# A change to a kernel

A Trainium2 kernel in raw Bass. Each change is traced through the code before it is run; then its result is given, and at the end why.

## The inputs

From the reference program:

~~~python
D_MODEL = 1024
BATCH = 1
SEQ = 512
DEPTH = 2
GRID_W = 64
CTX_LEN = 256
EPS = 1e-6
N_MOD = 6
HY_WIDTH = 512
HY_ORDER = 2
HY_BANDS = 16
HY_EMB = 1 + 2 * HY_BANDS
HY_FFN = 64
SHORT_K = 3
HY_FAST_DECAY = 0.3
HY_SLOW_DECAY = 1.5
HY_TARGET = 1e-2
MLA_HEADS = 8
QK_NOPE = 64
QK_ROPE = 32
V_DIM = 64
Q_LORA = 384
KV_LORA = 256
ROPE_PAIRS = QK_ROPE // 4
ROPE_BASE = 10000.0
ATTN_SCALE = (QK_NOPE + QK_ROPE) ** -0.5
Q_BLOCK = 128
N_GROUPS = 8
EXP_PER_GROUP = 8
N_EXPERTS = N_GROUPS * EXP_PER_GROUP
TOP_K = 2
D_EXPERT = 256
MOE_BLOCK = 128
HY_COLS = (HY_ORDER + 1) * HY_WIDTH
MLA_END = HY_COLS + Q_LORA + KV_LORA + QK_ROPE
IN_COLS = MLA_END + 2 * D_MODEL
kernel_name = "hyena_mla_hier_moe_dit_trunk"
~~~

The reference program's inputs, by name, type and shape:

~~~text
x: float32 [1, 512, 1024]
c: float32 [1, 1024]
ctx: float32 [1, 256, 1024]
c_ctx: float32 [1024]
w_ada: float32 [2, 1024, 6144]
b_ada: float32 [2, 6144]
norm1_g: float32 [2, 1024]
w_in: float32 [2, 1024, 4256]
q_norm_g: float32 [2, 384]
kv_norm_g: float32 [2, 256]
w_uq: float32 [2, 384, 768]
w_ukv: float32 [2, 256, 1024]
sc_w: float32 [2, 3, 1536]
sc_b: float32 [2, 1536]
flt_w1: float32 [2, 33, 64]
flt_b1: float32 [2, 64]
flt_freq: float32 [2, 64]
flt_w2: float32 [2, 64, 64]
flt_b2: float32 [2, 64]
flt_w3: float32 [2, 64, 2048]
flt_bias: float32 [2, 2, 512]
w_hy_o: float32 [2, 512, 1024]
w_mla_o: float32 [2, 512, 1024]
w_out: float32 [2, 1024, 1024]
norm2_g: float32 [2, 1024]
w_router_g: float32 [2, 1024, 8]
b_router_g: float32 [2, 8]
w_router_e: float32 [2, 1024, 64]
b_router_e: float32 [2, 64]
w_gate_e: float32 [2, 64, 1024, 256]
w_up_e: float32 [2, 64, 1024, 256]
w_down_e: float32 [2, 64, 256, 1024]
final_g: float32 [1024]
~~~

## The kernel

This version passes the check below. Parts that the changes do not touch are left out, as marked.

~~~python
import math
from contextlib import ExitStack, contextmanager
import concourse.bass as bass
from concourse import mybir
import numpy as np
F32 = mybir.dt.float32
I32 = mybir.dt.int32
ACT = mybir.ActivationFunctionType
ALU = mybir.AluOpType
AX = mybir.AxisListType
P = 128
D = 1024
KC = D // P
SEQ, CTX = 512, 256
TOK = SEQ + CTX
XT, CT = SEQ // P, CTX // P
TT = TOK // P
DEPTH = 2
EPS = 1e-6
N_MOD = 6
GRID_W = 64
HW = 512
HC = HW // P
BANDS, EMB, FFN = 16, 33, 64
# ... lines 25 to 44 left out
def layout_constants():
# ... lines 46 to 49 left out
    for name, n in (("x", SEQ), ("c", CTX)):
# ... lines 51 to 58 left out
        for tag, m in (("fc", fwd_c), ("fs", fwd_s), ("ic", inv_c), ("is", inv_s)):
# ... lines 60 to 66 left out
    rows = SEQ // GRID_W
    r, col = np.meshgrid(np.arange(rows), np.arange(GRID_W), indexing="ij")
# ... lines 69 to 72 left out
    rope = np.zeros((P, SEQ), f)
# ... lines 74 to 79 left out
    out["triu"] = np.triu(np.ones((P, P), f), 1)
# ... lines 81 to 87 left out
def stage(nc, name, signals, buffers=()):
    with ExitStack() as ctx:
        mine = {n: ctx.enter_context(nc.sbuf_tensor(f"{name}_{n}", shape, dt[0] if dt else F32))
                for n, shape, *dt in buffers}
        sems = {n: nc.alloc_semaphore(f"{name}_{n}") for n in signals}
        with nc.Block() as block:
            yield block, {**mine, **sems}
        nc.clear_and_free_semaphores(list(sems.values()))
        nc.all_engine_barrier()
class Chain:
    def __init__(self, eng, sem, start=0):
        self.eng, self.sem, self.n = eng, sem, start
    def __call__(self, ins):
        self.n = self.n + 1
        ins.then_inc(self.sem, 1)
        self.eng.wait_ge(self.sem, self.n)
def refined_rsqrt(nc, link, root, var, tmp):
    link(nc.vector.reciprocal(root, root))
    link(nc.vector.tensor_tensor(tmp, root, root, ALU.mult))
    link(nc.vector.scalar_tensor_tensor(tmp, tmp, -0.5, var, ALU.mult, ALU.mult))
    link(nc.vector.scalar_tensor_tensor(root, tmp, 1.5, root, ALU.add, ALU.mult))
# ... lines 109 to 115 stand in the diff
            sp.dma_start(m.ident[:], consts["ident"]).then_inc(s["consts_in"], 16)
            sp.dma_start(m.ones[:], consts["ones"]).then_inc(s["consts_in"], 16)
            for l in range(DEPTH):
                for at, n, src in rows_l[l]:
                    sp.dma_start(s["rows"][at:at + n, l], src).then_inc(s["rows_in"], 16)
            for at, n, src in rows_g:
                sp.dma_start(s["rows"][at:at + n, DEPTH], src).then_inc(s["rows_in"], 16)
            for t in range(TT):
                src = x[0, t * P:(t + 1) * P] if t < XT else ctx[0, (t - XT) * P:(t - XT + 1) * P]
                sp.dma_start(s["tok"][:, t], src).then_inc(s["tokens_in"], 16)
        @block.tensor
        def _(pe):
            pe.wait_ge(s["consts_in"], 32)
            pe.wait_ge(s["rows_in"], 16 * (sum(len(r) for r in rows_l) + len(rows_g)))
            for l in range(DEPTH + 1):
                n = R_ALL if l < DEPTH else RG_ALL
                last = nc.tensor.transpose(m.ps[:, 7, l * P:l * P + n], s["rows"][0:n, l], m.ident[0:n, 0:n])
            last.then_inc(s["pe_done"], 1)
            pe.wait_ge(s["tokens_in"], 16 * TT)
            for t in range(TT):
                for half in range(2):
                    n = 2 * t + half
                    if n >= 4:
                        pe.wait_ge(s["evac"], n - 3)
                    for c in range(4):
                        k = half * 4 + c
                        last = nc.tensor.transpose(m.ps[:, n % 4, c * P:(c + 1) * P], s["tok"][:, t, k * P:(k + 1) * P],
                                                   m.ident[:])
# ... lines 144 to 149 stand in the diff
                nc.vector.tensor_copy(m.resid[:, half * 4:half * 4 + 4, t * P:(t + 1) * P],
                                      m.ps[:, n % 4].rearrange("p (c t) -> p c t", c=4)).then_inc(s["evac"], 1)
        @block.scalar
        def _(act):
            act.wait_ge(s["pe_done"], 1)
            for l in range(DEPTH):
# ... lines 156 to 162 stand in the diff
ROUND = 1.5 * 2.0 ** 23
PI_BELOW = 3.1415925
def transfer_planes(t):
    return 2 * ((SEQ, CTX)[t] // P) + 1
def prepare_stage(nc, m, a, consts, dram):
    RING, COLS = 3, 512
    per = COLS // P
    BLOCKS = N_MOD * D // COLS
    sets = [(l, t) for l in range(DEPTH) for t, _, _ in spans(l < DEPTH - 1)]
    items = [(i, l, t, o) for i, (l, t) in enumerate(sets) for o in range(2)]
    NI = len(items)
# ... lines 174 to 193 stand in the diff
                eng.wait_ge(s["mod_done"], g + 1)
        @block.sync
        def _(sp):
# ... lines 197 to 212 stand in the diff
        def _(pe):
# ... lines 214 to 224 stand in the diff
                ada_wait(pe, EACH * (k - 1) - 1)
                for q in range(2 * J + 1):
                    if q < 2 * J:
# ... lines 228 to 234 stand in the diff
                        pe.wait_ge(s["sq_done"], 2 * before[k] + q)
                        if q == 1 and k:
                            pe.wait_ge(s["var_done"], k)
                            pe.wait_ge(s["fix_done"], k - 1) if k > 1 else None
                        nc.tensor.matmul(m.ps[:, 2 + e], m.ones[:], sq[:, (q - 1) % 2], start=j == 0,
                                         stop=j == J - 1).then_inc(s["sum_done"], 1)
            def transform(k):
                i, l, t, o = items[k]
                J, fc, fs = tiles[k], s[f"fc{t}"], s[f"fs{t}"]
                pe.wait_ge(s["fd_done"], 2 * k + 2)
                for j in range(J):
                    unit = before[k] + j
                    if unit >= 2:
# ... lines 248 to 255 stand in the diff
                    if j == 0:
# ... lines 257 to 280 stand in the diff
                J = tiles[k]
                for q in range(2 * J):
                    e, j = divmod(q, J)
                    act.wait_ge(s["f_done"], 2 * before[k] + q + 1)
                    if 2 * before[k] + q >= 2:
                        act.wait_ge(s["sum_done"], 2 * before[k] + q - 1)
                    nc.scalar.activation(sq[:, q % 2], f[:, k % 2, e, j], ACT.Square).then_inc(s["sq_done"], 1)
                act.wait_ge(s["var_done"], k + 1)
                nc.scalar.activation(rn[:], var[:], ACT.Sqrt).then_inc(s["root_done"], 1)
            def store(k):
                i, l, t, o = items[k]
                J = tiles[k]
                for j in range(J):
                    unit = before[k] + j
                    b, r = 4 + 2 * (unit % 2), unit % 3
                    act.wait_ge(s["unit_done"], unit + 1)
                    if unit >= 3:
                        act.wait_ge(hd[r], 16 * (unit // 3))
                    if j == 0:
                        if k:
                            act.wait_ge(s["c0_out"], 16 * k)
                        nc.scalar.activation(s["c0"][:], m.ps[:, b], ACT.Copy)
                    nc.scalar.activation(out[:, r, 0], m.ps[:, b], ACT.Copy)
                    nc.scalar.activation(out[:, r, 1], m.ps[:, b + 1], ACT.Copy).then_inc(s["h_done"], 1)
                    act.wait_ge(s["h_done"], unit + 1)
                    if j == 0:
                        act.wait_ge(s["nyq_done"], k + 1)
                        nc.scalar.activation(s["c0"][0:1], m.ps[0:1, 2], ACT.Copy)
                        nc.scalar.mul(out[0:1, r, 1], out[0:1, r, 1], 0.0).then_inc(s["fix_done"], 1)
# ... lines 310 to 324 stand in the diff
        @block.vector
        def _(dve):
# ... lines 327 to 333 stand in the diff
                    last = nc.vector.tensor_tensor(m.mod[:, l, t, at:at + per], got[:, t], m.cols[:, l, R_ADA + at:R_ADA + at + per], ALU.add)
                last.then_inc(s["mod_done"], 1)
            def decayed(k):
                i, l, t, o = items[k]
                J = tiles[k]
                if k >= 2:
                    dve.wait_ge(s["unit_done"], before[k - 1])
                    dve.wait_ge(s["nyq_done"], k - 1)
                for q in range(2 * J):
                    e, j = divmod(q, J)
# ... lines 344 to 349 stand in the diff
                nc.vector.tensor_scalar_add(var[:], m.ps[:, 2:4], EPS).then_inc(s["var_done"], 1)
                dve.wait_ge(s["root_done"], k + 1)
                refined_rsqrt(nc, link, rn[:], var[:], sq[:])
                for e in range(2):
                    for j in range(J):
# ... lines 355 to 377 stand in the diff
            for k in range(NI):
                if k + 1 < NI:
                    decayed(k + 1)
                mod(EACH * k)
                mod(EACH * k + 1)
                if k + 1 < NI:
                    normalised(k + 1)
                for g in range(2, EACH):
                    mod(EACH * k + g)
            dve.wait_ge(s["mod_done"], DEPTH * BLOCKS)
            for l in range(DEPTH):
                for t in range(2):
                    for k, (part, row) in enumerate(((1, R_G1), (4, R_G2))):
                        nc.vector.scalar_tensor_tensor(m.gain[:, l, t, k], m.mod[:, l, t, part * KC:(part + 1) * KC],
                                                       1.0, m.cols[:, l, row:row + KC], ALU.add, ALU.mult)
def norm_stage(nc, m, name, out, streams, gains, shifts, prefetch=None):
    n_tok = sum(n for _, _, n in streams)
    with stage(nc, name, ["sq_done", "sum_done", "chain", "root_done", "scaled"],
               [("sq", [P, 2, TOK]), ("rstd", [P, TOK]), ("var", [P, TOK])]) as (block, s):
# ... lines 397 to 400 left out
        def _(act):
            for c in range(KC):
                if c >= 2:
                    act.wait_ge(s["sum_done"], c - 1)
                nc.scalar.activation(s["sq"][:, c % 2, 0:n_tok], m.resid[:, c, 0:n_tok], ACT.Square).then_inc(s["sq_done"], 1)
            act.wait_ge(s["chain"], 1)
            nc.scalar.activation(r, var, ACT.Sqrt).then_inc(s["root_done"], 1)
            for c in range(KC):
                act.wait_ge(s["scaled"], c + 1)
                for t, at, n in streams:
# ... lines 411 to 413 left out
                    else:
                        nc.scalar.activation(o, o, ACT.Identity, scale=gains(t, c), bias=shifts(t, c))
        @block.tensor
        def _(pe):
            for c in range(KC):
                pe.wait_ge(s["sq_done"], c + 1)
                for t, at, n in streams:
                    last = nc.tensor.matmul(m.ps[:, t, 0:n], m.ones[:], s["sq"][:, c % 2, at:at + n],
                                            start=c == 0, stop=c == KC - 1)
                last.then_inc(s["sum_done"], 1)
        @block.vector
        def _(dve):
            link = Chain(dve, s["chain"])
            dve.wait_ge(s["sum_done"], KC)
# ... lines 428 to 434 left out
def hyena_in_stage(nc, m, l, w_in, streams):
# ... lines 436 to 439 left out
    first = {0: 1, 1: SEQ + 3}
    with stage(nc, f"hyin{l}", ["w0", "w1", "w_used", "mm_done", "p_done", "mid_done", "conv_done", "zeroed", "taps",
# ... lines 442 to 444 left out
        src = w_in[l].rearrange("(c p) n -> p c n", p=P)
# ... lines 446 to 448 left out
        def _(sp):
            for g in range(3):
                if g == 2:
                    sp.wait_ge(s["mm_done"], HC)
                sp.dma_start(s["w"][:, g % 2], src[:, :, g * HW:(g + 1) * HW]).then_inc(loaded[g % 2], 16)
# ... lines 454 to 478 left out
        def _(act):
            act.wait_ge(s["zeroed"], 1)
            for i in range(NT):
# ... lines 482 to 487 left out
                dst = s["conv"][:, i % 2] if i < 2 * HC else m.x2[:, i - 2 * HC]
# ... lines 489 to 494 left out
                if 2 <= i <= 2 * HC + 1:
                    k = i - 2
                    act.wait_ge(s["tr_done"], k + 1)
                    dst = m.v if k < HC else m.x1
# ... lines 499 to 506 left out
        def _(dve):
            nc.vector.memset(s["p"][:], 0.0).then_inc(s["zeroed"], 1)
            for i in range(NT):
                dst = s["conv"][:, i % 2] if i < 2 * HC else m.x2[:, i - 2 * HC]
# ... lines 511 to 522 left out
def conv_stage(nc, m, l, t, consts, dram):
    n, at, tag = (SEQ, 0, "x") if t == 0 else (CTX, SEQ, "c")
    J = n // P
    tok0 = at // P
    planes = transfer_planes(t)
    sems = ["fc_in", "fs_in", "inv_in", "h0_in", "h1_in", "unit_done", "t_done", "y_done", "inv_done", "inv_evac"]
    bufs = [("fc", [P, J, n]), ("fs", [P, J, n]), ("ic", [P, J, n]), ("is", [P, J, n]), ("h", [P, 2, planes, HW]),
            ("y", [P, 2, J, HW]), ("t", [P, 2, 4, HW])]
    with stage(nc, f"conv{l}{tag}", sems, bufs) as (block, s):
# ... lines 532 to 544 left out
        def _(pe):
            for o in range(2):
# ... lines 547 to 549 left out
                for j in range(J):
# ... lines 551 to 554 left out
                    for mat, bank, sem in ((s["fc"], b, s["fc_in"]), (s["fs"], b + 1, s["fs_in"])):
# ... lines 556 to 562 left out
                for j in range(J):
                    pe.wait_ge(s["y_done"], 2 * (o * J + j + 1))
                    for q in range(outs):
                        if j == 0 and o == 1:
                            pe.wait_ge(s["inv_evac"], J)
                        for e, mat in ((0, s["ic"]), (1, s["is"])):
                            first, stop = j == 0 and e == 0, j == J - 1 and e == 1
# ... lines 570 to 609 left out
def qkv_stage(nc, m, l, w_in, w_ukv, consts, streams_q):
    both = spans(True)
    NU = QC + KVC + 1
    src = w_in[l].rearrange("(c p) n -> p c n", p=P)
    with stage(nc, f"qkv{l}", ["w_in", "wkr_in", "wv_in", "rope_in", "zeroed", "swapped", "mm_done", "raw_done", "sq_done",
# ... lines 615 to 620 left out
        def _(sp):
            sp.dma_start(s["w"][:], src[:, :, Q0:KR0]).then_inc(s["w_in"], 16)
            sp.wait_ge(s["zeroed"], 1)
            sp.dma_start(s["wkr"][:, :, NOPE:QK], src[:, :, KR0:G0]).then_inc(s["wkr_in"], 16)
# ... lines 625 to 638 left out
        def _(pe):
            def sums(i):
                pe.wait_ge(s["sq_done"], i + 1)
# ... lines 642 to 645 left out
                last.then_inc(s["sum_done"], 1)
            pe.wait_ge(s["w_in"], 16)
            for i in range(NU):
                if i >= 2:
                    pe.wait_ge(s["sq_done"], i - 1)
# ... lines 651 to 671 left out
        def _(act):
            nc.scalar.mul(s["g"][:], m.cols[:, l, R_QG:R_QG + QC], SCALE)
            for i in range(NU - 1):
# ... lines 675 to 678 left out
                if i >= 2:
                    act.wait_ge(s["sum_done"], i - 1)
                for t, at, n in streams(i):
                    last = nc.scalar.activation(s["sq"][:, i % 2, at:at + n], m.ps[:, 2 * (i % 2) + t, 0:n], ACT.Square)
                last.then_inc(s["sq_done"], 1)
            act.wait_ge(s["dve"], 1)
            nc.scalar.activation(s["r"][:], s["var"][:], ACT.Sqrt).then_inc(s["root_done"], 1)
            for j in range(TT):
                act.wait_ge(s["v_done"], j + 1)
                nc.scalar.activation(m.vt[:, j], m.ps[:, j % 2], ACT.Copy).then_inc(s["v_evac"], 1)
        @block.vector
        def _(dve):
# ... lines 691 to 694 left out
            dve.wait_ge(s["sum_done"], QC + KVC)
# ... lines 696 to 716 left out
def attention_stage(nc, m, l, w_uq, w_ukv, streams_q):
# ... lines 718 to 725 left out
    with stage(nc, f"attn{l}", ["w0", "w1", "swapped", "turns", "proj_done", "q_done", "dve", "rot_done", "qk_done",
# ... lines 727 to 827 left out
        def _(act):
            act.sem_inc(s["exp_done"], 2)
            act.sem_inc(s["ta_done"], 1)
            def copy_projected(i, h):
# ... lines 832 to 840 left out
                nc.scalar.activation(s["q"][0:QK, h, 0:SEQ], m.ps[0:QK, b], ACT.Copy).then_inc(s["qk_done"], 1)
            def exponential(i, u):
# ... lines 843 to 846 left out
                nc.scalar.activation(s["p"][:, u % 2, 0:nk], m.ps[:, b:b + 2].rearrange("p b k -> p (b k)")[:, 0:nk], ACT.Exp,
                                     bias=s["nm"][:, u % 2:u % 2 + 1], accum_out=s["sum"][:, u % 4:u % 4 + 1]).then_inc(s["exp_done"], 1)
            def copy_transposed(i, u):
# ... lines 850 to 853 left out
                nc.scalar.activation(s["pt"][:, u % 2, 0:n], m.ps[:, 4, 0:n * P].rearrange("p (k q) -> p k q", q=P),
                                     ACT.Copy).then_inc(s["ta_done"], 1)
# ... lines 856 to 864 left out
        def _(dve):
# ... lines 866 to 878 left out
            def maximum(i, u):
# ... lines 880 to 883 left out
                nc.vector.tensor_reduce(s["nm"][:, u % 2:u % 2 + 1], m.ps[:, b:b + 2].rearrange("p b k -> p (b k)")[:, 0:nk],
                                        axis=AX.X, op=ALU.max, negate=True).then_inc(s["max_done"], 1)
# ... lines 886 to 915 left out
def merge_stage(nc, m, l, w_in, w_hy_o, w_mla_o, streams):
# ... lines 917 to 921 left out
    with stage(nc, f"merge{l}", ["w0", "w1", "mm_done", "sig_done", "prod_done", "mix_done"],
# ... lines 923 to 925 left out
        def _(sp):
            with sp.Fori(0, KC // 2) as i:
                for b in range(2):
                    sp.wait_ge(s["mm_done"], i * (2 * NS) + (b + 1) * NS)
                    for at, n, src, col in ((0, KC, w_src, G0), (KC, KC, w_src, G0 + D), (2 * KC, HC, hy_src, 0),
                                            (2 * KC + HC, HC, mla_src, 0)):
                        sp.dma_start(s["w"][:, b, at:at + n], src[:, :, bass.ds(i * (2 * P) + (b * P + col), P)]).then_inc(loaded[b], 16)
# ... lines 933 to 979 left out
def out_stage(nc, m, l, w_out, streams):
    src = w_out[l].rearrange("(c p) n -> p c n", p=P)
    with stage(nc, f"out{l}", ["w0", "w1", "w_used", "mm_done", "evac"], [("w", [P, 2, KC, 4 * P])]) as (block, s):
        loaded = [s["w0"], s["w1"]]
        @block.sync
        def _(sp):
            for g in range(2):
                sp.dma_start(s["w"][:, g], src[:, :, g * 4 * P:(g + 1) * 4 * P]).then_inc(loaded[g], 16)
        @block.tensor
        def _(pe):
            for k in range(KC):
                if k % 4 == 0:
                    pe.wait_ge(loaded[k // 4], 16)
                if k >= 2:
                    pe.wait_ge(s["evac"], k - 1)
# ... lines 995 to 1000 left out
        def _(dve):
            for k in range(KC):
                dve.wait_ge(s["mm_done"], k + 1)
                for t, at, n in streams:
                    r = m.resid[:, k, at:at + n]
                    last = nc.vector.scalar_tensor_tensor(r, m.ps[:, 2 * (k % 2) + t, 0:n], m.mod[:, l, t, 2 * KC + k:2 * KC + k + 1],
                                                          r, ALU.mult, ALU.add)
                last.then_inc(s["evac"], 1)
class Memory:
    pass
def chip_memory(nc, ctx):
    def sb(name, shape, dtype=F32):
        return ctx.enter_context(nc.sbuf_tensor(name, shape, dtype))
    m = Memory()
    m.resid = sb("resid", [P, KC, TOK])
    m.ident = sb("ident", [P, P])
# ... lines 1017 to 1023 stand in the diff
    m.table = sb("table", [P, NE + overflow_blocks(TOK)], I32)
    m.over = sb("over", [P, 1 + overflow_blocks(TOK)], I32)
    m.ps = ctx.enter_context(nc.psum_tensor("ps", [P, 8, 512], F32))
    return m
def mixers(nc, m, l, a, consts, dram):
    last = l == DEPTH - 1
    streams = spans(not last)
    def buffer(scope, name, shape):
        return scope.enter_context(nc.sbuf_tensor(f"{name}{l}", shape, F32))
    with ExitStack() as whole:
        m.u = buffer(whole, "u", [P, KC, TOK])
        norm_stage(nc, m, f"norm1_{l}", m.u, spans(True), lambda t, c: m.gain[:, l, t, 0, c:c + 1],
                   lambda t, c: m.mod[:, l, t, c:c + 1])
        m.yh = buffer(whole, "yh", [P, HC, TOK])
        with ExitStack() as part:
            m.v = buffer(part, "v", [P, TT, HW])
            m.x1 = buffer(part, "x1", [P, TT, HW])
            m.x2 = buffer(part, "x2", [P, HC, TOK])
# ... lines 1042 to 1044 left out
        m.ya = buffer(whole, "ya", [P, HC, TOK])
        with ExitStack() as part:
            m.qn = buffer(part, "qn", [P, QC, TOK])
            m.kvn = buffer(part, "kvn", [P, KVC, TOK])
            m.key = buffer(part, "key", [P, 2, TOK])
            m.vt = buffer(part, "vt", [P, TT, HEADS * VD])
            m.rope = buffer(part, "rope", [P, SEQ])
            qkv_stage(nc, m, l, a["w_in"], a["w_ukv"], consts, streams)
            attention_stage(nc, m, l, a["w_uq"], a["w_ukv"], streams)
        m.mix = buffer(whole, "mix", [P, KC, TOK])
        merge_stage(nc, m, l, a["w_in"], a["w_hy_o"], a["w_mla_o"], streams)
        out_stage(nc, m, l, a["w_out"], streams)
def table_rows(a):
    def rows(v):
        return v.rearrange("(r p) -> r p", p=P)
    per_layer = [((R_G1, KC, rows(a["norm1_g"][l])), (R_G2, KC, rows(a["norm2_g"][l])), (R_ADA, N_MOD * KC, rows(a["b_ada"][l])),
                  (R_QG, QC, rows(a["q_norm_g"][l])), (R_KVG, KVC, rows(a["kv_norm_g"][l])),
                  (R_SCW, 9 * HC, a["sc_w"][l].rearrange("k (r p) -> (k r) p", p=P)), (R_SCB, 3 * HC, rows(a["sc_b"][l])))
                 for l in range(DEPTH)]
    return per_layer, ((RG_C, KC, rows(a["c"][0])), (RG_CC, KC, rows(a["c_ctx"])), (RG_F, KC, rows(a["final_g"])))
A_ALL = 2 * TOK
# ... lines 1066 to 1068 left out
def router_stage(nc, m, l, a, consts, streams, dram):
# ... lines 1070 to 1076 left out
    sems = ["consts_in", "wr_in", "bias_in", "tr_done", "lg_done", "tr_evac_a", "tr_evac_v", "lg_evac", "u_out0", "u_out1", "dve",
# ... lines 1078 to 1087 left out
    with stage(nc, f"route{l}", sems, bufs) as (block, s):
        u_out = [s["u_out0"], s["u_out1"]]
        @block.sync
        def _(sp):
            sp.dma_start(s["wr"][:, :, 0:NG], a["w_router_g"][l].rearrange("(c p) n -> p c n", p=P)).then_inc(s["wr_in"], 16)
            sp.dma_start(s["wr"][:, :, NG:R], a["w_router_e"][l].rearrange("(c p) n -> p c n", p=P)).then_inc(s["wr_in"], 16)
            sp.dma_start(s["bias"][:, 0:NG], a["b_router_g"][l].partition_broadcast(P)).then_inc(s["bias_in"], 16)
            sp.dma_start(s["bias"][:, NG:R], a["b_router_e"][l].partition_broadcast(P)).then_inc(s["bias_in"], 16)
            sp.dma_start(s["triu"][:], consts["triu"]).then_inc(s["consts_in"], 16)
            sp.dma_start(s["iota"][:], consts["iota"]).then_inc(s["consts_in"], 16)
            sp.wait_ge(s["filled"], 1)
            sp.dma_start(table.rearrange("(s b) o -> s (b o)", b=NB), s["fill"][:]).then_inc(s["fill_out"], 16)
            for j in range(NT):
                sp.wait_ge(s["tr_evac_a"], j + 1)
                sp.wait_ge(s["tr_evac_v"], j + 1)
                for k in range(2):
                    sp.dma_start(dram["u"][k * TOK + j * P:k * TOK + (j + 1) * P], s["utok"][:, j % 2]).then_inc(u_out[j % 2], 16)
# ... lines 1105 to 1121 left out
        def _(pe):
# ... lines 1123 to 1136 left out
            pe.wait_ge(s["consts_in"], 32)
# ... lines 1138 to 1146 left out
        def _(act):
            for j in range(NT):
# ... lines 1149 to 1151 left out
                nc.scalar.activation(s["utok"][:, j % 2, 0:512], m.ps[:, 2 * (j % 2)], ACT.Copy).then_inc(s["tr_evac_a"], 1)
# ... lines 1153 to 1157 left out
        def _(dve):
# ... lines 1159 to 1168 left out
            dve.wait_ge(s["consts_in"], 32)
# ... lines 1170 to 1206 left out
                last = nc.vector.tensor_tensor(s["sel"][:, k].rearrange("p t (g j) -> p t g j", g=NG), hot_over,
                                               over(hot[:, :, None, :], NT, NG, EG), ALU.mult)
            link(last)
            nc.vector.tensor_tensor(s["both"][:], s["sel"][:, 0], s["sel"][:, 1], ALU.add).then_inc(s["hot_done"], 1)
# ... lines 1211 to 1264 left out
        last = nc.tensor.transpose(ps[:, c * SLOTS:(c + 1) * SLOTS], src.rearrange("p (q c) -> p c q", c=n)[:, c], ident[0:SLOTS, 0:SLOTS])
# ... lines 1266 to 1270 left out
def moe_stage(nc, m, l, a, dram, ring):
    wgu, wd, loaded = ring
    sems = ["g0", "g1", "g2", "g3", "s0", "s1", "zeroed", "gu_done", "xt_done", "ht_done", "down_done",
# ... lines 1274 to 1276 left out
    with stage(nc, f"moe{l}", sems, bufs) as (block, s):
# ... lines 1278 to 1293 left out
        def _(sp):
            def load(j, b, r):
# ... lines 1296 to 1323 left out
        def _(pe):
            def x_transposes(j, b, r):
# ... lines 1326 to 1328 left out
                strided_transposes(nc, m.ps[:, 2 + b % 2], xg[:, b], KC, m.ident).then_inc(s["xt_done"], 1)
# ... lines 1330 to 1334 left out
            def body(j, b, r):
# ... lines 1336 to 1346 left out
                strided_transposes(nc, m.ps[:, 4], h[:, b % 2], 2, m.ident).then_inc(s["ht_done"], 1)
# ... lines 1348 to 1360 left out
        def _(act):
# ... lines 1362 to 1368 left out
            def body(j, b, r):
                wait(act, s["gu_done"], j + 1)
                wait(act, s["h_done"], j - 1)
                nc.scalar.activation(sg[SLOTS:2 * SLOTS, b % 2], m.ps[0:SLOTS, b % 2, 0:DE], ACT.Silu).then_inc(s["silu_done"], 1)
# ... lines 1373 to 1380 left out
        def _(dve):
            y_half = copy_y(dve, s["yb"], nc.vector.tensor_copy, 1)
            def body(j, b, r):
                wait(dve, s["silu_done"], j + 1)
# ... lines 1385 to 1394 left out
def overflow_stage(nc, m, l, a, dram, n_tok):
    NOV = overflow_blocks(n_tok)
    sems = ["w_in", "idx_done", "g_in", "sc_out", "pe_done", "x_evac", "silu_done", "h_done", "ht_evac", "y_evac", "zeroed", "turns",
# ... lines 1398 to 1400 left out
    with stage(nc, f"over{l}", sems, bufs) as (block, s):
# ... lines 1402 to 1407 left out
        def _(sp):
            sp.sem_inc(s["pe_done"], 4)
            def body(i):
                e = sp.value_load(m.over[0:1, bass.ds(i + 1, 1)], min_val=0, max_val=NE - 1)
                sp.wait_ge(s["pe_done"], i * 4 + 4)
# ... lines 1413 to 1433 left out
        def _(pe):
            def body(i):
                pe.wait_ge(s["g_in"], i * 16 + 16)
                pe.sem_inc(s["turns"], 1)
                strided_transposes(nc, m.ps[:, 0], s["xg"][:], KC, m.ident).then_inc(s["pe_done"], 1)
                pe.wait_ge(s["w_in"], i * 48 + 48)
                pe.wait_ge(s["x_evac"], i + 1)
                gate_up(nc, m.ps[:, 1], s["xt"], s["wgu"]).then_inc(s["pe_done"], 1)
                pe.wait_ge(s["h_done"], i + 1)
                pe.sem_inc(s["turns"], 1)
                strided_transposes(nc, m.ps[:, 2], s["h"][:], 2, m.ident).then_inc(s["pe_done"], 1)
                pe.wait_ge(s["ht_evac"], i + 1)
                down_both(nc, m.ps[:, 3], s["ht"], s["wd"]).then_inc(s["pe_done"], 1)
            blocks(pe, body)
        @block.scalar
        def _(act):
            def body(i):
                act.wait_ge(s["pe_done"], i * 4 + 6)
                nc.scalar.activation(s["sg"][SLOTS:2 * SLOTS], m.ps[0:SLOTS, 1, 0:DE], ACT.Silu).then_inc(s["silu_done"], 1)
            blocks(act, body)
        @block.vector
        def _(dve):
            def body(i):
                dve.wait_ge(s["block_done"], i + 1)
                nc.vector.tensor_scalar(s["idx"][:], m.table[0:SLOTS, bass.ds(i + NE, 1)], 0.0, None, ALU.add).then_inc(s["idx_done"], 1)
                dve.wait_ge(s["pe_done"], i * 4 + 5)
                nc.vector.tensor_copy(s["xt"][:], m.ps[:, 0].rearrange("p (c q) -> p c q", c=KC)).then_inc(s["x_evac"], 1)
                dve.wait_ge(s["silu_done"], i + 1)
                nc.vector.tensor_tensor(s["h"][:], m.ps[SLOTS:2 * SLOTS, 1, 0:DE], s["sg"][SLOTS:2 * SLOTS], ALU.mult).then_inc(s["h_done"], 1)
                dve.wait_ge(s["pe_done"], i * 4 + 7)
                nc.vector.tensor_copy(s["ht"][:], m.ps[:, 2, 0:2 * SLOTS].rearrange("p (c q) -> p c q", c=2)).then_inc(s["ht_evac"], 1)
                dve.wait_ge(s["pe_done"], i * 4 + 8)
# ... lines 1466 to 1468 left out
def combine_stage(nc, m, l, dram, streams):
    work = [(t, at // P + j) for t, at, n in streams for j in range(n // P)]
    with stage(nc, f"comb{l}", ["y0", "y1", "y2", "y3", "half_done", "sum_done", "tr_done", "evac"],
# ... lines 1472 to 1474 left out
        def _(sp):
            for j, (t, tile) in enumerate(work):
                if j >= 4:
                    sp.wait_ge(s["sum_done"], j - 3)
# ... lines 1479 to 1489 left out
        def _(pe):
            for j, (t, tile) in enumerate(work):
                pe.wait_ge(s["sum_done"], j + 1)
                if j >= 2:
                    pe.wait_ge(s["evac"], j - 1)
# ... lines 1495 to 1498 left out
        def _(dve):
            def add(j):
# ... lines 1501 to 1506 left out
                last.then_inc(s["evac"], 1)
            for j, (t, tile) in enumerate(work):
                dve.wait_ge(s["half_done"], j + 1)
                nc.vector.scalar_tensor_tensor(s["c"][:, j % 2], s["y"][:, j % 4, 1], m.weight[:, 1, tile:tile + 1], s["c"][:, j % 2],
                                               ALU.mult, ALU.add).then_inc(s["sum_done"], 1)
# ... lines 1512 to 1514 left out
def store_stage(nc, m, out):
    with stage(nc, "store", ["tr_done", "evac", "out0", "out1"], [("o", [P, 2, D])]) as (block, s):
        @block.tensor
        def _(pe):
            for j in range(XT):
                if j >= 2:
                    pe.wait_ge(s["evac"], j - 1)
# ... lines 1522 to 1525 left out
        def _(dve):
            for j in range(XT):
# ... lines 1528 to 1530 left out
                nc.vector.tensor_copy(s["o"][:, j % 2], m.ps[:, 2 * (j % 2):2 * (j % 2) + 2].rearrange("p b k -> p (b k)")).then_inc(s["evac"], 1)
        @block.sync
        def _(sp):
            for j in range(XT):
                sp.wait_ge(s["evac"], j + 1)
# ... lines 1536 to 1592 left out
~~~

## The check

Each version is built for the chip and then run in the instruction-level simulator with its race detector on. The run must end, and the outputs must be finite and agree with the reference within bounds. A version can fail by a data race, a semaphore race, a deadlock, NaN or inf, wrong values, a read of memory that it has not written, or a refusal by the build. The simulator fills memory that was never written with NaN and refuses most reads of bytes that still belong to an earlier tile.

## Change 1, to the kernel above

~~~diff
--- before.py
+++ after.py
@@ -109,7 +109,7 @@
 def spans(with_ctx):
     return ((0, 0, SEQ), (1, SEQ, CTX)) if with_ctx else ((0, 0, SEQ),)
 def load_stage(nc, m, x, ctx, rows_l, rows_g, consts):
-    with stage(nc, "load", ["tokens_in", "rows_in", "consts_in", "pe_done", "evac", "silu_done"],
+    with stage(nc, "load", ["tokens_in", "rows_in", "consts_in", "pe_done", "evac", "silu_done", "sil_zeroed"],
                [("tok", [P, TT, D]), ("rows", [P, DEPTH + 1, P])]) as (block, s):
         @block.sync
         def _(sp):
@@ -144,6 +144,7 @@
                     last.then_inc(s["pe_done"], 1)
         @block.vector
         def _(dve):
+            nc.vector.memset(m.sil[:], 0.0).then_inc(s["sil_zeroed"], 1)
             for n in range(2 * TT):
                 t, half = n // 2, n % 2
                 dve.wait_ge(s["pe_done"], n + 2)
@@ -156,7 +157,8 @@
                 nc.scalar.activation(m.cols[:, l, 0:R_ALL], m.ps[:, 7, l * P:l * P + R_ALL], ACT.Copy)
             nc.scalar.activation(m.gcols[:, 0:RG_ALL], m.ps[:, 7, DEPTH * P:DEPTH * P + RG_ALL],
                                  ACT.Copy).then_inc(s["silu_done"], 1)
-            nc.scalar.activation(m.sil[:], m.ps[:, 7, DEPTH * P:DEPTH * P + 2 * KC].rearrange("p (s c) -> p c s", s=2),
+            act.wait_ge(s["sil_zeroed"], 1)
+            nc.scalar.activation(m.sil[:, :, 0:2], m.ps[:, 7, DEPTH * P:DEPTH * P + 2 * KC].rearrange("p (s c) -> p c s", s=2),
                                  ACT.Silu)
 TWO_PI = 2.0 * math.pi
 TWO_PI_HI = 6.28125
@@ -174,20 +176,20 @@
     EACH = DEPTH * BLOCKS // NI
     tiles = [(SEQ, CTX)[t] // P for _, _, t, _ in items]
     before = [sum(tiles[:k]) for k in range(NI + 1)]
-    lens = [(SEQ, CTX)[t] for _, t in sets]
-    sems = ["ada0_in", "ada1_in", "ada2_in", "w_used", "small_in", "mats_in", "mlp_done", "sines", "dve", "h3_done", "f_done", "sq_done", "sum_done",
+    sems = ["ada0_in", "ada1_in", "ada2_in", "small_in", "mats_in", "mlp_done", "sines", "dve", "h3_done", "f_done", "sq_done", "sum_done",
             "var_done", "root_done", "fd_done", "unit_done", "nyq_done", "h_done", "fix_done", "h0_out", "h1_out", "h2_out", "c0_out",
-            "mod_done"]
+            "rows_done", "rows_evac", "cols_done", "mod_done"]
     bufs = [("w", [P, RING, KC, COLS]), ("fc0", [P, XT, SEQ]), ("fs0", [P, XT, SEQ]), ("fc1", [P, CT, CTX]), ("fs1", [P, CT, CTX]),
             ("decay0", [P, XT, HW]), ("decay1", [P, CT, HW]), ("feat0", [EMB, SEQ]), ("feat1", [EMB, CTX]),
-            ("w1", [EMB, DEPTH, FFN]), ("w2", [FFN, DEPTH, FFN]), ("w3", [FFN, DEPTH, 4 * HW]), ("vec", [FFN, DEPTH, 3]),
-            ("bias", [1, DEPTH, 2, HW]), ("a", [FFN, SEQ]), ("k", [FFN, SEQ]), ("h", [FFN, len(sets), SEQ]),
+            ("w1", [EMB, DEPTH, FFN]), ("w2", [P, FFN]), ("w3", [P, 4 * HW]), ("vec", [P, 3]),
+            ("bias", [1, DEPTH, 2, HW]), ("a", [P, TOK]), ("k", [P, TOK]), ("h", [P, TOK]), ("rows", [P, 2, COLS]), ("sel", [P, 2]),
             ("f", [P, 2, 2, XT, HW]), ("sq", [P, 2, HW]), ("var", [P, 2, HW]), ("rn", [P, 2, HW]), ("out", [P, 3, 2, HW]),
             ("c0", [P, HW])]
     with stage(nc, "prep", sems, bufs) as (block, s):
         loaded, hd = [s["ada0_in"], s["ada1_in"], s["ada2_in"]], [s["h0_out"], s["h1_out"], s["h2_out"]]
         f, sq, var, rn, out = s["f"], s["sq"], s["var"], s["rn"], s["out"]
         SMALL = DEPTH * 7 + 2
+        of_layer = [slice(l * FFN, (l + 1) * FFN) for l in range(DEPTH)]
         ada_src = a["w_ada"].rearrange("l (c p) n -> l p c n", p=P)
         def ada_wait(eng, g):
             if g >= 0:
@@ -197,16 +199,17 @@
             for t, tag in ((0, "x"), (1, "c")):
                 sp.dma_start(s[f"feat{t}"][:], consts[f"feat_{tag}"]).then_inc(s["small_in"], 16)
             for l in range(DEPTH):
-                for dst, src in ((s["w1"][:, l], a["flt_w1"][l]), (s["w2"][:, l], a["flt_w2"][l]), (s["w3"][:, l], a["flt_w3"][l]),
-                                 (s["vec"][:, l, 0:1], a["flt_b1"][l][:, None]), (s["vec"][:, l, 1:2], a["flt_freq"][l][:, None]),
-                                 (s["vec"][:, l, 2:3], a["flt_b2"][l][:, None]), (s["bias"][0:1, l], a["flt_bias"][l][None])):
+                at = of_layer[l]
+                for dst, src in ((s["w1"][:, l], a["flt_w1"][l]), (s["w2"][at], a["flt_w2"][l]), (s["w3"][at], a["flt_w3"][l]),
+                                 (s["vec"][at, 0:1], a["flt_b1"][l][:, None]), (s["vec"][at, 1:2], a["flt_freq"][l][:, None]),
+                                 (s["vec"][at, 2:3], a["flt_b2"][l][:, None]), (s["bias"][0:1, l], a["flt_bias"][l][None])):
                     sp.dma_start(dst, src).then_inc(s["small_in"], 16)
             for t, tag in ((0, "x"), (1, "c")):
                 for name in ("decay", "fc", "fs"):
                     sp.dma_start(s[f"{name}{t}"][:], consts[f"{name}_{tag}"].rearrange("(j p) k -> p j k", p=P)).then_inc(s["mats_in"], 16)
             for g in range(DEPTH * BLOCKS):
                 if g >= RING:
-                    sp.wait_ge(s["w_used"], g - RING + 1)
+                    sp.wait_ge(s["rows_done"], g - RING + 1)
                 sp.dma_start(s["w"][:, g % RING], ada_src[g // BLOCKS, :, :, (g % BLOCKS) * COLS:(g % BLOCKS + 1) * COLS]
                              ).then_inc(loaded[g % RING], 16)
         @block.tensor
@@ -214,11 +217,24 @@
             def ada(g):
                 pe.wait_ge(loaded[g % RING], 16 * (g // RING + 1))
                 ada_wait(pe, g - 2)
+                for c in range(KC // 4):
+                    for q in range(4):
+                        k = q * KC // 4 + c
+                        last = nc.tensor.matmul(m.ps[32 * q:32 * q + 32, g % 2], m.sil[:, k], s["w"][:, g % RING, k],
+                                                start=c == 0, stop=c == KC // 4 - 1)
+                last.then_inc(s["rows_done"], 1)
+            def ada_columns(g):
+                pe.wait_ge(s["rows_evac"], g + 1)
                 for j in range(per):
-                    for c in range(KC):
-                        last = nc.tensor.matmul(m.ps[:, g % 2, 2 * j:2 * j + 2], s["w"][:, g % RING, c, j * P:(j + 1) * P], m.sil[:, c],
-                                                start=c == 0, stop=c == KC - 1)
-                last.then_inc(s["w_used"], 1)
+                    last = nc.tensor.matmul(m.ps[:, g % 2, 2 * j:2 * j + 2], s["rows"][:, g % 2, j * P:(j + 1) * P], s["sel"][:],
+                                            start=True, stop=True)
+                last.then_inc(s["cols_done"], 1)
+            def adas(first, n):
+                for g in range(first, first + n):
+                    ada(g)
+                    if g > first:
+                        ada_columns(g - 1)
+                ada_columns(first + n - 1)
             def taps(k):
                 i, l, t, o = items[k]
                 J = tiles[k]
@@ -228,7 +244,8 @@
                         e, j = divmod(q, J)
                         if q >= 2:
                             pe.wait_ge(s["f_done"], 2 * before[k] + q - 1)
-                        nc.tensor.matmul(m.ps[:, q % 2], s["h"][:, i, j * P:(j + 1) * P], s["w3"][:, l, (2 * o + e) * HW:(2 * o + e + 1) * HW],
+                        nc.tensor.matmul(m.ps[:, q % 2], s["h"][of_layer[l], t * SEQ + j * P:t * SEQ + (j + 1) * P],
+                                         s["w3"][of_layer[l], (2 * o + e) * HW:(2 * o + e + 1) * HW],
                                          start=True, stop=True).then_inc(s["h3_done"], 1)
                     if q >= 1:
                         e, j = divmod(q - 1, J)
@@ -248,8 +265,7 @@
                         pe.wait_ge(s["h_done"], unit - 1)
                     b = 4 + 2 * (unit % 2)
                     for x in range(J):
-                        nc.tensor.matmul(m.ps[:, b], fc[:, x, j * P:(j + 1) * P], f[:, k % 2, 0, x], start=x == 0, stop=False)
-                    nc.tensor.matmul(m.ps[:, b], m.ones[0:1], s["bias"][0:1, l, o], start=False, stop=True)
+                        nc.tensor.matmul(m.ps[:, b], fc[:, x, j * P:(j + 1) * P], f[:, k % 2, 0, x], start=x == 0, stop=x == J - 1)
                     for x in range(J):
                         last = nc.tensor.matmul(m.ps[:, b + 1], fs[:, x, j * P:(j + 1) * P], f[:, k % 2, 1, x], start=x == 0, stop=x == J - 1)
                     last.then_inc(s["unit_done"], 1)
@@ -257,24 +273,25 @@
                         if k + 1 < NI:
                             pe.wait_ge(s["var_done"], k + 2)
                         for x in range(J):
-                            nc.tensor.matmul(m.ps[0:1, 2], fs[:, x, 0:1], f[:, k % 2, 0, x], start=x == 0, stop=False)
-                        nc.tensor.matmul(m.ps[0:1, 2], m.ones[0:1, 0:1], s["bias"][0:1, l, o], start=False, stop=True).then_inc(s["nyq_done"], 1)
+                            last = nc.tensor.matmul(m.ps[0:1, 2], fs[:, x, 0:1], f[:, k % 2, 0, x], start=x == 0, stop=x == J - 1)
+                        last.then_inc(s["nyq_done"], 1)
             pe.wait_ge(s["small_in"], 16 * SMALL)
-            for i, (l, t) in enumerate(sets):
-                n = lens[i]
-                nc.tensor.matmul(m.ps[0:FFN, 4, 0:n], s["w1"][:, l], s[f"feat{t}"][:], start=True, stop=True).then_inc(s["mlp_done"], 1)
-                pe.wait_ge(s["sines"], 2 * i + 1)
-                nc.tensor.matmul(m.ps[0:FFN, 5, 0:n], s["w2"][:, l], s["h"][:, i, 0:n], start=True, stop=True).then_inc(s["mlp_done"], 1)
-                pe.wait_ge(s["sines"], 2 * i + 2)
+            for k in range(2):
+                if k:
+                    pe.wait_ge(s["sines"], 1)
+                for l in range(DEPTH):
+                    for t, at, n in spans(True):
+                        last = nc.tensor.matmul(m.ps[of_layer[l], 4 + 2 * k + t, 0:n], s["w2"][of_layer[l]] if k else s["w1"][:, l],
+                                                s["h"][of_layer[l], at:at + n] if k else s[f"feat{t}"][:], start=True, stop=True)
+                last.then_inc(s["mlp_done"], 1)
+            pe.wait_ge(s["sines"], 2)
             taps(0)
             for k in range(NI):
                 if k + 1 < NI:
                     taps(k + 1)
-                ada(EACH * k)
-                ada(EACH * k + 1)
+                adas(EACH * k, 2)
                 transform(k)
-                for g in range(2, EACH):
-                    ada(EACH * k + g)
+                adas(EACH * k + 2, EACH - 2)
         @block.scalar
         def _(act):
             def squares(k):
@@ -310,15 +327,25 @@
                         act.wait_ge(s["fix_done"], k + 1)
                         act.dma_start(dram["h"][l][t][o, :, 2 * J], s["c0"][:]).then_inc(s["c0_out"], 16)
                     act.dma_start(dram["h"][l][t][o, :, 2 * j:2 * j + 2], out[:, r]).then_inc(hd[r], 16)
-            for i in range(len(sets)):
-                for k in range(2):
-                    act.wait_ge(s["dve"], 12 * i + 6 * (k + 1))
-                    nc.scalar.activation(s["h"][:, i, 0:lens[i]], s["a"][:, 0:lens[i]], ACT.Sin).then_inc(s["sines"], 1)
+            def evacuate(g):
+                act.wait_ge(s["rows_done"], g + 1)
+                if g >= 2:
+                    act.wait_ge(s["cols_done"], g - 1)
+                nc.scalar.activation(s["rows"][:, g % 2], m.ps[:, g % 2], ACT.Copy).then_inc(s["rows_evac"], 1)
+            for k in range(2):
+                act.wait_ge(s["dve"], 6 * (k + 1))
+                if k:
+                    act.wait_ge(s["mlp_done"], 2)
+                nc.scalar.activation(s["h"][:], s["a"][:], ACT.Sin).then_inc(s["sines"], 1)
             squares(0)
             for k in range(NI):
                 if k + 1 < NI:
                     squares(k + 1)
+                evacuate(EACH * k)
+                evacuate(EACH * k + 1)
                 store(k)
+                for g in range(2, EACH):
+                    evacuate(EACH * k + g)
             for r in range(3):
                 act.wait_ge(hd[r], 16 * len(range(r, before[NI], 3)))
             act.wait_ge(s["c0_out"], 16 * NI)
@@ -327,7 +354,7 @@
             link = Chain(dve, s["dve"])
             def mod(g):
                 l, blk = divmod(g, BLOCKS)
-                dve.wait_ge(s["w_used"], g + 1)
+                dve.wait_ge(s["cols_done"], g + 1)
                 got = m.ps[:, g % 2, 0:2 * per].rearrange("p (j s) -> p s j", s=2)
                 at = blk * per
                 for t in range(2):
@@ -344,6 +371,7 @@
                     dve.wait_ge(s["h3_done"], 2 * before[k] + q + 1)
                     nc.vector.tensor_tensor(f[:, k % 2, e, j], m.ps[:, q % 2], s[f"decay{t}"][:, j], ALU.mult).then_inc(s["f_done"], 1)
             def normalised(k):
+                _, l, _, o = items[k]
                 J = tiles[k]
                 g = f[:, k % 2]
                 dve.wait_ge(s["sum_done"], 2 * before[k + 1])
@@ -355,23 +383,23 @@
                         last = nc.vector.tensor_tensor(g[:, e, j], g[:, e, j], rn[:, e], ALU.mult)
                 link(last)
                 link(nc.vector.memset(g[0:1, 1, 0], 0.0))
+                link(nc.vector.tensor_tensor(g[0:1, 0, 0], g[0:1, 0, 0], s["bias"][0:1, l, o], ALU.add))
                 nc.vector.tensor_tensor(g[:, 0, 0:J], g[:, 0, 0:J], g[:, 1, 0:J], ALU.add).then_inc(s["fd_done"], 1)
                 dve.wait_ge(s["fd_done"], 2 * k + 1)
                 nc.vector.scalar_tensor_tensor(g[:, 1, 0:J], g[:, 1, 0:J], -2.0, g[:, 0, 0:J], ALU.mult, ALU.add).then_inc(s["fd_done"], 1)
             dve.wait_ge(s["small_in"], 16 * SMALL)
-            for i, (l, t) in enumerate(sets):
-                n = lens[i]
-                x, kk = s["a"][:, 0:n], s["k"][:, 0:n]
-                for k in range(2):
-                    dve.wait_ge(s["mlp_done"], 2 * i + k + 1)
-                    link(nc.vector.tensor_scalar(x, m.ps[0:FFN, 4 + k, 0:n], s["vec"][:, l, 2 * k:2 * k + 1], s["vec"][:, l, 1:2],
-                                                 ALU.add, ALU.mult))
-                    link(nc.vector.tensor_scalar(kk, x, 1.0 / TWO_PI, ROUND, ALU.mult, ALU.add))
-                    link(nc.vector.tensor_scalar_sub(kk, kk, ROUND))
-                    link(nc.vector.scalar_tensor_tensor(x, kk, -TWO_PI_HI, x, ALU.mult, ALU.add))
-                    link(nc.vector.scalar_tensor_tensor(x, kk, -(TWO_PI - TWO_PI_HI), x, ALU.mult, ALU.add))
-                    link(nc.vector.tensor_scalar(x, x, PI_BELOW, -PI_BELOW, ALU.min, ALU.max))
-                    dve.wait_ge(s["sines"], 2 * i + k + 1)
+            nc.vector.tensor_reduce(s["sel"][:], m.ident.rearrange("p (q r) -> p r q", q=4)[:, 0:2], AX.X, ALU.add)
+            x, kk = s["a"][:], s["k"][:]
+            for k in range(2):
+                dve.wait_ge(s["mlp_done"], k + 1)
+                link(nc.vector.tensor_scalar(x, m.ps[:, 4 + 2 * k:6 + 2 * k].rearrange("p b n -> p (b n)")[:, 0:TOK],
+                                             s["vec"][:, 2 * k:2 * k + 1], s["vec"][:, 1:2], ALU.add, ALU.mult))
+                link(nc.vector.tensor_scalar(kk, x, 1.0 / TWO_PI, ROUND, ALU.mult, ALU.add))
+                link(nc.vector.tensor_scalar_sub(kk, kk, ROUND))
+                link(nc.vector.scalar_tensor_tensor(x, kk, -TWO_PI_HI, x, ALU.mult, ALU.add))
+                link(nc.vector.scalar_tensor_tensor(x, kk, -(TWO_PI - TWO_PI_HI), x, ALU.mult, ALU.add))
+                link(nc.vector.tensor_scalar(x, x, PI_BELOW, -PI_BELOW, ALU.min, ALU.max))
+                dve.wait_ge(s["sines"], k + 1)
             dve.wait_ge(s["mats_in"], 16 * 6)
             decayed(0)
             normalised(0)
@@ -1017,7 +1045,7 @@
     m.ones = sb("ones", [P, P])
     m.cols = sb("cols", [P, DEPTH, R_ALL])
     m.gcols = sb("gcols", [P, RG_ALL])
-    m.sil = sb("sil", [P, KC, 2])
+    m.sil = sb("sil", [P, KC, 32])
     m.mod = sb("mod", [P, DEPTH, 2, N_MOD * KC])
     m.gain = sb("gain", [P, DEPTH, 2, 2, KC])
     m.weight = sb("weight", [P, 2, TT])
~~~

### Trace

1. Hunks in order.
 - `load_stage`: new semaphore `sil_zeroed`, a DVE memset of `m.sil`, an ACT wait, and Silu into `m.sil[:, :, 0:2]`.
 - `prepare_stage` buffers: `w2`, `w3`, `vec`, `a`, `k`, `h` restacked with layer l on partitions 64l to 64l+63; new `rows`, `sel`; semaphores `rows_done`, `rows_evac`, `cols_done` replace `w_used`.
 - SP: destinations sliced by `of_layer`; the ring now waits on `rows_done`.
 - PE: `ada` writes 32-row quadrants of bank g%2, `ada_columns` folds them, `adas` orders both; taps slice by layer; bias matmuls removed; the MLP is batched into banks 4 to 7.
 - ACT: new `evacuate`; two Sin calls; new places in the main loop.
 - DVE: `mod` waits on `cols_done`; bias added in `normalised`; `sel` built; MLP chain runs twice.
 - `m.sil` grows to [P, 8, 32].

2. Load stage. Could Silu write `m.sil` before the memset lands? `act.wait_ge(s["sil_zeroed"], 1)` precedes it. The PSUM view `p (s c) -> p c s` is [128, 8, 2] and so is the target. Columns 2 to 31 stay zero, and `prep` starts after the barrier in `stage`. This closes.

3. Space. In `prep`, bytes per partition change: w2 −256, w3 −8192, vec −12, a and k +2048, h −3072, rows +4096, sel +8, sil +960, which is about −4420. Other stages carry 960 bytes more of `sil`; their totals cannot be formed from the printed lines, and the growth is small.

4. MLP. At k=0, `w1[:, l]` is [33, 64] and goes to `m.ps[64l:64l+64, 4+t]`. PE then raises `mlp_done` to 1. DVE reads banks 4 and 5 as 1024 columns cut to 768; 512 + 256 were written on both halves, so nothing is unwritten. The chain reaches `dve` 6, ACT's first Sin waits for 6 and raises `sines` to 1. At k=1, PE waits `sines` 1 and writes banks 6 and 7; DVE passes `mlp_done` 2 and, through `dve.wait_ge(s["sines"], k + 1)`, rewrites `a` only after the first Sin. ACT waits `dve` 12 and `mlp_done` 2 before overwriting `h`. The order holds.

5. Do the two k=1 row tiles collide? Layer 0 uses rows 0 to 63 and output quadrants 0 and 1; layer 1 uses rows 64 to 127 and quadrants 2 and 3 of the same bank. The Trainium skill's PSUM page quotes the vendor as forbidding different row tiles in one bank at the same time, while its measured collision was in one bank and quadrant. That leaves a chip-level doubt, not a certain failure.

6. `sel`. The view gives sel[p, r] = sum over q of ident[p, 32q + r], so it is 1 where p % 32 equals r. DVE issues it before the linked chain that PE reaches through `sines` 2, so it precedes the first read. It is a plain free-axis reduction over SBUF. The printed call elsewhere names `axis=` and `op=`; here they are positional, in that same order.

7. Arithmetic of `ada`. k = 2q + c with c in 0, 1 covers chunks 0 to 7. Each quadrant's c=0 matmul has `start`, and the PSUM page limits the clear to the written quadrants, so the four groups in the bank do not disturb each other. Rows 32q and 32q+1 hold partials; `ada_columns` sums them over q into columns 2j, 2j+1, which is what `mod` reads. The values are right.

8. Bias. The old matmul added the bias to every frequency of the cosine transform, which equals adding it to tap 0. The new line adds it to `g[0:1, 0, 0]` after the reverse tap 0 is zeroed. The sum g0+g1 then has it, and −2·g1 + sum = g0 − g1 has it too; row 0 of the sine matrix is zero if it is a sine of index 0, whose constants are in lines left out. The algebra fits.

9. Ring and slots. `rows` slot g%2 is rewritten after `cols_done` g−1, so after `ada_columns(g-2)`. Bank g%2 is rewritten after `ada_wait(pe, g - 2)`. `w` slot g%3 is reloaded after `rows_done` g−2. All three guard their reuse.

10. Does the new dependency through ACT fit the three programs' orders? EACH = 2·12/6 = 4. For k=0 the queues are:
 - PE: `taps(1)`, `ada(0)`, `ada(1)`, `ada_columns(0)`, `ada_columns(1)`, `transform(0)`.
 - ACT: `squares(1)`, `evacuate(0)`, `evacuate(1)`, `store(0)`.
 - DVE: `decayed(1)`, `mod(0)`, `mod(1)`, `normalised(1)`.

11. State before it: DVE has run `decayed(0)` and `normalised(0)`, so `var_done` is 1; `squares(0)` passed its wait for 1. In `squares(1)` the squares run as `f_done` rises from `decayed(1)`, and PE's sums proceed in `taps(1)`. PE's wait `pe.wait_ge(s["var_done"], k)` is for 1 and passes. The tail of `squares(1)` is `act.wait_ge(s["var_done"], k + 1)`, a wait for 2.

12. Who raises `var_done` to 2? Only the `tensor_scalar_add(var[:], m.ps[:, 2:4], EPS)` line of `normalised(1)`. On DVE that comes after `mod(0)`, whose first act is `dve.wait_ge(s["cols_done"], g + 1)`, a wait for 1.

13. `cols_done` 1 comes from `ada_columns(0)`, which starts with `pe.wait_ge(s["rows_evac"], g + 1)`, a wait for 1. PE gets there: `taps(1)` finishes, `ada(0)` needs only the load, and `ada(1)` has no wait on `mod`.

14. `rows_evac` 1 comes only from `evacuate(0)` on ACT, and the loop places it after `squares(k + 1)`. ACT is still at the `var_done` 2 wait. The ring closes: ACT waits on DVE, DVE on PE, PE on ACT. Each wait sits in its engine's own instruction stream, so no later instruction can pass it.

15. Was the ring there before? `mod(0)` used to wait on `w_used`, raised by PE alone, so DVE could go on to `normalised(1)` without anything that ACT issues behind its `var_done` 2 wait. The added evacuation creates the third edge. No timing avoids it, since every wait needs an increment that program order puts behind another of the three.

16. Remaining places: the Nyquist matmul keeps its `nyq_done` increment on the last product, and `sel`, `vec` and `w3` are filled before use. These do not matter once the first turn stalls.

17. Weighing: the stall at k=0 of `prep` is certain on every schedule. The row-tile question in step 5 and the positional arguments in step 6 are only possible. The forecast is a deadlock, with ACT in `squares(1)`, DVE in `mod(0)` and PE in `ada_columns(0)`.

Verdict before the run: it deadlocks (chance of passing: 3 in 100).

### Result

The version deadlocked.

~~~text
DeadlockException: Deadlock detected!
simulate(): machine quiescent with 58 timeline(s) still parked — deadlock:
  core 0 I-1055: parked on SemWait { wait: SyncWait { sync_type: semaphore, id: 112, ant_name: Some("prep_var_done"), wait_mode: sem_ge_imm, wait_value: Some(2), wait_reg: None }, receive_overhead_ns: 8 }
  core 0 I-1461: parked on SemWait { wait: SyncWait { sync_type: semaphore, id: 125, ant_name: Some("prep_cols_done"), wait_mode: sem_ge_imm, wait_value: Some(1), wait_reg: None }, receive_overhead_ns: 7 }
[cut]
~~~

## Trying a fix

Steps 11 to 14 found it: `prep_var_done` 2 is ACT's wait in `squares(1)`, `prep_cols_done` 1 is DVE's in `mod(0)`; the message is cut before PE's. Normalising before every `mod` removes DVE's edge and leaves the evacuation unchanged.

~~~diff
--- before.py
+++ after.py
@@ -407,9 +407,6 @@
                 if k + 1 < NI:
                     decayed(k + 1)
-                mod(EACH * k)
-                mod(EACH * k + 1)
-                if k + 1 < NI:
                     normalised(k + 1)
-                for g in range(2, EACH):
+                for g in range(EACH):
                     mod(EACH * k + g)
             dve.wait_ge(s["mod_done"], DEPTH * BLOCKS)
~~~

`normalised(k + 1)` needs only `taps(k + 1)` and `squares(k + 1)`, both ahead of this turn's `ada` and `evacuate`, so ACT gets `var_done` and then raises `rows_evac`. The later waits on `cols_done`, `mod_done` and `h_done` also point backwards in the three orders. No count or buffer changes. The remaining risk is a fault the stall hid, in `sel`, the quadrant matmuls or the bias at tap 0. Chance of passing: 87 in 100.

The patched version passed the check.

The run confirms that the stall is gone and that the check finds no second fault behind it; the patched version was not run on a chip. The patch cures the fault and keeps the whole change. It gives up issuing the turn's first two `mod` calls ahead of `normalised(k + 1)`. ACT is another place: its `var_done` wait and Sqrt could follow the first two `evacuate` calls.

## Why change 1 failed

The deciding rule is in the code: each awaited increment stood, in its own engine's program order, behind a wait that another engine of the ring had to satisfy. A chip would hang as well (not run): the Trainium skill's page on debugging hangs names unsatisfiable semaphore waits as a usual cause.

The trace in hindsight. Steps 10 to 14 decided it: they set the three queues side by side and closed the ring. Recounted and holding: EACH 4, the −4420 bytes of step 3, the ring and slot values of step 9. The patched version keeps the positional reduction arguments of step 6, so the builder accepts them, and the two row tiles of step 5, so the simulator does not object; what a chip does with those tiles stays open. Step 3 left the other stages' totals open, and the pass gives no sign against them. Step 8 looked at row 0 of the sine matrix too simply. The Nyquist product multiplies the cosine data by `fs[:, x, 0:1]`, so column 0 is not a plain sine. Its entry at tap 0 has to be 1, not 0, for the new line to replace the removed Nyquist bias matmul. What that column adds to frequency 0 of the sine output is cleared by `nc.scalar.mul(out[0:1, r, 1], out[0:1, r, 1], 0.0)`. The constants are in left-out lines, so this is inferred from the printed use and from the pass; the conclusion of step 8 stands.

To carry over. When a change routes a producer's result through another engine, write out each engine's queue for the first loop turn, and for any later turn whose waits differ, and check that the new middle step is not issued behind a wait that depends, through the other engines, on that step.
